# A change to a kernel

A Trainium2 kernel in raw Bass. Each change is traced through the code before it is run; then its result is given, and at the end why.

## The inputs

From the reference program:

~~~python
D_MODEL = 1024
BATCH = 1
SEQ = 256
DEPTH = 2
PLE_DIM = 256
Q_BLOCK = 128
RNN_WIDTH = 512
RNN_BLOCKS = 8
CONV_WIDTH = 4
LRU_C = 8.0
DSA_HEADS = 8
DSA_HEAD_DIM = 64
IDX_HEADS = 4
IDX_DIM = 64
DSA_TOPK_MAX = 256
MLA_HEADS = 16
MLA_Q_LORA = 512
MLA_KV_LORA = 256
MLA_NOPE = 64
MLA_ROPE = 32
MLA_V = 64
ROPE_BASE = 10000.0
D_FF = 4 * D_MODEL
DN_ALPHA = (2 * DEPTH) ** 0.25
DN_BETA = (8 * DEPTH) ** -0.25
LN_EPS = 1e-5
RMS_EPS = 1e-6
N_EVEN = (DEPTH + 1) // 2
N_ODD = DEPTH // 2
EVEN_SPLITS = (RNN_WIDTH, RNN_WIDTH, DSA_HEADS * DSA_HEAD_DIM, DSA_HEAD_DIM, DSA_HEAD_DIM,
               IDX_HEADS * IDX_DIM, IDX_DIM, IDX_HEADS)
EVEN_IN = sum(EVEN_SPLITS)
EVEN_MIX = RNN_WIDTH + DSA_HEADS * DSA_HEAD_DIM
MLA_DOWN = MLA_Q_LORA + MLA_KV_LORA + MLA_ROPE
MLA_MIX = MLA_HEADS * MLA_V
MIX_WIDTH = D_MODEL // 2
RET_HEAD_DIM = 128
RET_HEADS = MIX_WIDTH // RET_HEAD_DIM
RET_CHUNK = 128
RWKV_HEAD_DIM = 64
RWKV_HEADS = MIX_WIDTH // RWKV_HEAD_DIM
AAA_LORA = 64
def setup_inputs(seed=0):
    out = dict(first_inputs(seed))
    for name, value in second_inputs(seed + 1).items():
        if name != "x":
            out[name + "_2"] = value
    return out
def setup_inputs(seed=0):
    import zlib
    import numpy as np
    out = dict(_drawn_inputs(seed))
    spreads = {}
    factors = {'hy_conv_b': 5.038,
     'hy_ga_b': 8.0,
     'hy_gx_b': 8.0,
     'mla_q_norm': 8.0,
     'mla_kv_norm': 8.0,
     'norm1_g_2': 3.151,
     'norm2_g_2': 3.28,
     'final_norm_g_2': 8.563,
     'b_gate_2': 8.0,
     'ret_gn_g_2': 8.0,
     'rwkv_k_k_2': 32.28,
     'rwkv_k_a_2': 4.115,
     'rwkv_gn_g_2': 31.327,
     'b_router_group_2': 7.672,
     'b_router_expert_2': 14.646}
    for name, (base, spread) in spreads.items():
        noise = np.random.default_rng([zlib.crc32(name.encode()), seed]).standard_normal(out[name].shape)
        drawn = base * np.exp(spread * noise) if base else spread * noise
        out[name] = __import__('jax').numpy.asarray(drawn.astype(out[name].dtype))
    for name, factor in factors.items():
        out[name] = (out[name] * factor).astype(out[name].dtype)
    return out
~~~

## The kernel

This version passes the check below. Parts that the changes do not touch are left out, as marked.

~~~python
import math
from contextlib import ExitStack
import numpy as np
import concourse.bass as bass
from concourse import mybir
from concourse.alu_op_type import AluOpType as ALU
ACT = mybir.ActivationFunctionType
AX = mybir.AxisListType
F32 = mybir.dt.float32
I32 = mybir.dt.int32
P = 128
D = 1024
KT = D // P
S = 256
TT = S // P
# ... lines 16 to 38 left out
SLOTS = 4
SLOT = 4096
BANKS = 4
# ... lines 42 to 100 left out
for _l in range(DEPTH):
    for _n in ("ln1_g", "ln1_b", "ln2_g", "ln2_b"):
        VECTORS.append((f"{_n}{_l}", KT, _n, _l))
# ... lines 104 to 107 left out
for _l in range(DEPTH):
    VECTORS += [(f"norm1_g{_l}", KT, "norm1_g_2", _l), (f"norm2_g{_l}", KT, "norm2_g_2", _l),
                (f"b_ada{_l}", 48, "b_ada_2", _l), (f"b_gate{_l}", 24, "b_gate_2", _l),
                (f"ret_gn{_l}", 4, "ret_gn_g_2", _l), (f"mu{_l}", 14, "rwkv_mu_2", _l),
                (f"w0{_l}", 4, "rwkv_w0_2", _l), (f"a0{_l}", 4, "rwkv_a0_2", _l),
                (f"k_k{_l}", 4, "rwkv_k_k_2", _l), (f"k_a{_l}", 4, "rwkv_k_a_2", _l),
                (f"r_k{_l}", 4, "rwkv_r_k_2", _l), (f"rw_gn{_l}", 4, "rwkv_gn_g_2", _l)]
    VECTORS += [(f"cw{_l}{i}", 4, "conv_w_2", (_l, i)) for i in range(3)]
# ... lines 116 to 120 left out
STREAM = [("hy_in", (0, 1), 2), ("hy_out", (2, 3), 1)]
for _l in range(DEPTH):
    if _l == 1:
        STREAM += [("mla_down", (0, 1), 1), ("mla_uq", (2, 3), 1), ("mla_ukv", (0,), 1), ("mla_out", (2, 3), 1)]
    STREAM += [(f"ple_proj{_l}", (1,), 1), (f"mlp{_l}", (0, 1, 2, 3), 4), (f"ple_gate{_l}", (0, 1), 1)]
for _l in range(DEPTH):
    STREAM += [(f"mid_even{_l}", (2,), 11), (f"mid_odd{_l}", (3,), 10), (f"w_o_tail{_l}", (0,), 1)]
# ... lines 128 to 133 left out
for _l in range(DEPTH):
    for _c in range(MOE_CHUNKS):
        _s = CHUNK_SLOTS[_c % N_CHUNK_SLOTS]
        _uses[_s] += 1
        CHUNK_AT[_l, _c] = (_s, 16 * _uses[_s])
BANK_USES = [("x_in", 4), ("hy_kv", 2), ("dsa_v", 1), ("idx", 4), ("hy_xr", 2), ("hy_yr0", 1), ("rg_gates", 4),
# ... lines 140 to 148 stand in the diff
                  (f"mx{_l}", 8)]
    for _j in range(15):
        BANK_USES += [(f"step{_l}_{_j}", 1)]
        if 5 <= _j < 9:
            BANK_USES += [(f"rot{_l}_{_j - 5}", 1)]
        if _j == 10:
            BANK_USES += [(f"ret_v{_l}", 2)]
        if _j == 11:
            BANK_USES += [(f"ret_k{_l}", 1)]
        if _j == 12:
            BANK_USES += [(f"ret_s{_l}", 2)]
        if _j == 13:
            BANK_USES += [(f"ret_state{_l}", 1)]
    BANK_USES += [(f"turn{_l}", 4), (f"lev{_l}_0", 12), (f"lev{_l}_1", 12), (f"lev{_l}_2", 8), (f"ret_y{_l}", 2),
                  (f"nrr{_l}_0", 6), (f"ret_t{_l}", 2), (f"nrr{_l}_1", 6), (f"rec{_l}_0", 4), (f"rec{_l}_1", 3),
                  (f"rw_t{_l}", 1), (f"rconst{_l}", 1), (f"rw_u{_l}", 1),
                  (f"raw{_l}", 1), (f"sq_sum{_l}", 1), (f"logits{_l}", 1), (f"tok{_l}", 4)]
    BANK_USES += [(f"{_n}{_l}", 1) for _n in (("over", "rw_row", "places"), ("places", "over", "rw_row"))[_l]]
BANK_USES += [("x_out", 4)]
# ... lines 168 to 171 left out
BANK_AT, _n = {}, 0
for _name, _k in BANK_USES:
    BANK_AT[_name] = _n
# ... lines 175 to 187 left out
def filled(n, i=0):
    return i + (n // BANKS + 1)
def emptied(n, i=0):
    return i + n // BANKS
# ... lines 192 to 201 left out
def build(nc, a, out):
    with ExitStack() as ctx:
# ... lines 204 to 212 left out
        R = sb("R", [P, KT, S])
        SQ = sb("SQ", [P, KT, S])
        POOL_CD = sb("PRGT", [P, 80, S])
        PR, GTYB = POOL_CD[:, 0:IN_TILES, :], POOL_CD[:, IN_TILES:IN_TILES + 36, :]
        GT, YB = GTYB[:, 0:24, :], GTYB[:, 24:36, :]
        stat = sb("stat", [P, 2, S])
        pin = sb("pin", [P, 2, S])
        pT = sb("pT", [P, 2, S])
# ... lines 221 to 227 left out
        cosT, sinT = pin[:, 0, :], pin[:, 1, :]
        posi = pT[:, 1, :].bitcast(I32)
        bank = [ctx.enter_context(nc.psum_tensor(f"bank{b}", [P, 512], F32)) for b in range(8)]
        acc = bank[4:8]
        cw_dram = nc.dram_tensor("expert_weights", (DEPTH, N_EXP, S), F32).ap()
        def C(name):
            o, w = CONST_AT[name]
            return const[:, o:o + w]
# ... lines 236 to 238 left out
        def bk(n):
            return bank[n % BANKS]
        def two(ap):
            return ap.rearrange("p (a b) -> p a b", a=2)
        def flat(ap):
            return ap.rearrange("p a b -> p (a b)")
        def bcast(ap, n):
            return ap.unsqueeze(1).to_broadcast([ap.shape[0], n, ap.shape[1]])
        names = [
            "inputs_loaded", "x_loaded", "p_loaded", "small_loaded", "pos_loaded",
            "lam_abs", "lam_log", "lam_ready", "conv_taps", "conv_done", "rg_input", "decay_tanh", "decay_den", "decay_sqrt", "gelu_in", "gelu_sig", "rec_done", "part_full", "part_read",
            "dsa_max", "dsa_exp", "dsa_sum", "dsa_probs", "probs_turned", "probs_read", "att_full", "att_read",
# ... lines 251 to 260 left out
        sems = {n: ctx.enter_context(nc.semaphore(n)) for n in names}
        bank_full = [ctx.enter_context(nc.semaphore(f"bank_full{b}")) for b in range(BANKS)]
        dense_full = [ctx.enter_context(nc.semaphore(f"dense_full{b}")) for b in range(BANKS)]
        dense_read = [ctx.enter_context(nc.semaphore(f"dense_read{b}")) for b in range(BANKS)]
        bank_read = [ctx.enter_context(nc.semaphore(f"bank_read{b}")) for b in range(BANKS)]
        slot_full = [ctx.enter_context(nc.semaphore(f"slot_full{s}")) for s in range(SLOTS)]
        chunk_full = [ctx.enter_context(nc.semaphore(f"chunk_full{s}")) for s in range(N_CHUNK_SLOTS)]
        spill = [{n: ctx.enter_context(nc.semaphore(f"{n}_{l}")) for n in
                  ("spill_stored", "spill_cw", "spill_slot0", "spill_slot1", "spill_slot2", "spill_full", "spill_read", "spill_turned", "spill_x", "spill_sig", "spill_gated",
                   "spill_h", "spill_down")} for l in range(DEPTH)]
# ... lines 271 to 277 stand in the diff
        RELU = flat(GT[:, 4:12, :]).rearrange("p (h c) -> p h c", h=IDX_H)
        VI = GT[:, 12:13, :]
        TAP = (SQ[:, 0:4, :], SQ[:, 4:8, :], R[:, 4:8, :])
        MIX = YB[:, 0:8, :]
        QH = PR[:, 0:16, :]
        KH = GT[:, 0:16, :]
        VH = PR[:, 16:24, :]
        CQ = PR[:, 24:30, :]
        KRAW = PR[:, 30, :]
        KROT = PR[:, 31, :]
        QRAW, QSIN, QCOS = R[:, 0:4, :], R[:, 4:8, :], hT[:, 0:4, :]
# ... lines 289 to 291 left out
        ADA_N = 6 * D // 2
# ... lines 293 to 301 left out
        QD_, QI_ = R[:, 0:4, :], R[:, 4:8, :]
        WIN, ROWS, PART = flat(R[:, 0:2, :]), R[:, 0, :], R[:, 1, :]
        M16, X16 = (R[:, q, :].rearrange("p (g j) -> p g j", j=16) for q in (2, 3))
# ... lines 305 to 309 left out
        SIG, STATE, SQR = R[:, 4:8, :], flat(PR[:, 0:2, :]), flat(PR[:, 2:4, :])
# ... lines 311 to 313 left out
        RK = [flat(R[:, 4:8, :]), flat(PR[:, 8:12, :])]
        YC, YSQ = [flat(PR[:, 12 + 2 * c:14 + 2 * c, :]) for c in range(TT)], flat(SC[:, 24:26, :])
        S1 = flat(pT[:, :, :])
        flag = sb("flag", [1, 1], I32)
        XS, YE = flat(R[:, 0:4, :]), flat(R[:, 4:8, :])
# ... lines 319 to 331 left out
        def _(sp):
            L = Count()
            released = [None] * SLOTS
            down = [0]
            def stream(name, srcs, per_bank, between=None):
                slots = SLOT_AT[name]
                times = [t for n_, _, t in STREAM if n_ == name][0]
                def body(i):
                    for j, (s, u) in enumerate(slots):
                        kind, k, stride = per_bank[j]
                        if isinstance(i, int):
                            if released[s]:
                                sp.wait_ge(*released[s])
# ... lines 345 to 350 left out
                        for dst, src in srcs(i, j):
                            sp.dma_start(dst, src).then_inc(slot_full[s], 16)
# ... lines 353 to 361 left out
                for j, (s, _) in enumerate(slots):
# ... lines 363 to 366 left out
                    else:
                        released[s] = (sems["down_done"], down[0] + k + 1 + stride * (times - 1))
# ... lines 369 to 379 left out
            sp.dma_start(R[:].rearrange("p (t k) s -> p t (k s)", t=TT), a["x"][0].rearrange("(t p) d -> p t d", p=P)).then_inc(sems["x_loaded"], 16)
# ... lines 381 to 391 left out
            for s, n in ((0, BANK_AT["hy_yr1"]), (1, BANK_AT["hy_q"] + 1)):
                released[s] = (bank_full[n % BANKS], filled(n))
            lin8("hy_out", a["hy_w_out"][0])
            def mlp(l):
                w1, w2 = a["mlp_w1"][l], a["mlp_w2"][l]
                nm = f"mlp{l}"
# ... lines 398 to 417 left out
            def ple_proj(l):
                stream(f"ple_proj{l}", lambda i, j: [(ring[1][:, 0:2048].rearrange("p (k n) -> p k n", k=2),
                                                      a["ple_w_proj"][l].rearrange("(k p) n -> p k n", p=P))],
# ... lines 421 to 427 stand in the diff
            mlp(0)
            wd = a["mla_w_down"][0]
            stream("mla_down", lambda i, j: [
                (ring[j][:].rearrange("p (k n) -> p k n", k=KT)[:, :, 0:(512, 288)[j]],
                 wd[:, j * 512:(512, 800)[j]].rearrange("(k p) n -> p k n", p=P))], [("bank", 1, 1), ("bank", 3, 1)])
            uq = a["mla_w_uq"][0]
# ... lines 434 to 444 stand in the diff
            mlp(1)
            sp.wait_ge(bank_full[(BANK_AT["ple_proj1"] + 3) % BANKS], filled(BANK_AT["ple_proj1"] + 3))
            sp.dma_start(posi, a["positions_2"].to_broadcast([P, S])).then_inc(sems["pos_loaded"], 16)
            for l in range(DEPTH):
                def weights(q):
                    s = 3 if q in (17, 19) or (q % 2 and q < 17) else 2
                    if q < 2:
                        sp.wait_ge(*released[s])
# ... lines 453 to 455 left out
                    if q < 10:
                        c = 512 * BLOCK_ORDER[q]
                        src, dst = a["w_in_2"][l][:, c:c + 512], ring[s][:, :].rearrange("p (k n) -> p k n", k=KT)
                    elif q == 10:
                        src, dst = a["w_in_2"][l][:, 5120:5376], ring[s][:, 0:2048].rearrange("p (k n) -> p k n", k=KT)
                    elif q < 17:
                        c = 512 * (q - 11)
                        src, dst = a["w_gate_2"][l][:, c:c + 512], ring[s][:, :].rearrange("p (k n) -> p k n", k=KT)
                    elif q < 20:
                        src, dst = a["w_branch_2"][l, (2, 0, 1)[q - 17]], ring[s][:, :].rearrange("p (k n) -> p k n", k=4)
                    else:
                        src, dst = a["w_o_2"][l][:, 0:512], ring[s][:, :].rearrange("p (k n) -> p k n", k=KT)
                    sp.dma_start(dst, src.rearrange("(k p) n -> p k n", p=P)).then_inc(slot_full[s], 16)
# ... lines 469 to 511 left out
                for c in range(MOE_CHUNKS - N_CHUNK_SLOTS, MOE_CHUNKS):
                    s, _ = CHUNK_AT[l, c]
                    if s < SLOTS:
                        released[s] = (sems["chunk_used"], c0 + c + 1)
# ... lines 516 to 535 left out
            sp.dma_start(out[0].rearrange("(t p) d -> p t d", p=P), R[:].rearrange("p (t k) s -> p t (k s)", t=TT)).then_inc(sems["out_stored"], 16)
            sp.wait_ge(sems["out_stored"], 16)
        @block.tensor
        def _(pe):
# ... lines 540 to 542 left out
            def mul(o, lhsT, rhs, first=True, last=True, **kw):
                return mm(o, lhsT=lhsT, rhs=rhs, start=first, stop=last, **kw)
# ... lines 545 to 547 left out
            def pair(n, lhs, rhs, K, i=0, w=S, rows=slice(0, P), ready=None):
                pe.wait_ge(bank_read[n % BANKS], emptied(n, i))
# ... lines 550 to 579 left out
            def norm_of_sum(last_ready):
# ... lines 581 to 585 left out
                add_up(TOTAL, tiles_of(R, 3), False, True).then_inc(sems["norm_sum"], 1)
# ... lines 587 to 627 left out
            for j, (c_twice, c_once) in enumerate(((0, 128), (384, 256))):
                n = n0 + j
                pe.wait_ge(bank_read[n % BANKS], emptied(n))
# ... lines 631 to 638 left out
            pe.wait_ge(bank_read[n % BANKS], emptied(n))
# ... lines 640 to 649 left out
            for h in range(IDX_H):
                pe.wait_ge(bank_read[(n0 + h) % BANKS], emptied(n0 + h))
# ... lines 652 to 663 left out
            for g in range(2):
                for j in range(2):
                    n = n0 + 2 * g + j
                    pe.wait_ge(bank_read[n % BANKS], emptied(n))
# ... lines 668 to 678 left out
            def attention(name, pairs, done, q, k, v, ahead=None, beside=None):
                n0 = BANK_AT[name]
                def logits(hp):
                    for h in range(2):
                        n = n0 + 2 * hp + h
                        pe.wait_ge(bank_read[n % BANKS], emptied(n))
# ... lines 685 to 687 left out
                def turn(hp):
                    pe.wait_ge(sems["dsa_probs"], done + hp + 1)
                    for h in range(2):
                        if done + hp:
                            pe.wait_ge(sems["probs_read"], 2 * (done + hp) + h - 1)
                        for c in range(3):
                            ins = nc.tensor.transpose(acc[h][:, c * P:(c + 1) * P],
                                                      LG[:, hp % 3, h, c * P:(c + 1) * P], C("ident"))
                        ins.then_inc(sems["probs_turned"], 1)
                def output(hp):
# ... lines 698 to 705 stand in the diff
                        mul(o[hs, 0:S], v(hp, h, 0), PTB[:, hp % 2, h, 0:S], True, False, skip_group_check=True)
                        ins = mul(o[hs, P:S], v(hp, h, 1), PTB[:, hp % 2, h, S:S + P], False, True, skip_group_check=True)
                    ins.then_inc(sems["att_full"], 1)
                for hp in range(3):
                    logits(hp)
                if ahead:
                    ahead()
# ... lines 713 to 720 left out
            def lin_out(name, done, pairs):
                pe.wait_ge(sems["att_read"], done + pairs)
                lin8(name, lambda k: MIX[:, k, :])
            def hy_out_half(j, o, tiles, fresh):
                s, u = SLOT_AT["hy_out"][j // 2]
# ... lines 726 to 734 left out
            def rec_parts():
                pe.wait_ge(sems["rec_done"], 1)
                for j in (2, 3):
                    hy_out_half(j, acc[j], REC, True).then_inc(sems["part_full"], 1)
            def rec_held(hp):
                if hp in (1, 2):
                    n = BANK_AT["hy_out"] + hp - 1
                    pe.wait_ge(bank_read[n % BANKS], emptied(n))
                    hy_out_half(hp - 1, bk(n), REC, True)
            def hy_out_rest():
                pe.wait_ge(sems["att_read"], 4)
                for j in range(4):
                    n = BANK_AT["hy_out"] + j
                    if j >= 2:
                        pe.wait_ge(bank_read[n % BANKS], emptied(n))
# ... lines 750 to 768 stand in the diff
                         lambda k: pT[:, k, :], 2)
                pe.wait_ge(sems["norm_var"], L.seen["norm_var"])
                nm = f"mlp{l}"
# ... lines 772 to 794 left out
                for q in range(3):
                    pe.wait_ge(bank_read[(a0 + q) % BANKS], emptied(a0 + q))
# ... lines 797 to 802 left out
                for q in range(3):
                    pe.wait_ge(bank_read[(a0 + q) % BANKS], filled(a0 + q))
                    pe.wait_ge(bank_read[(t0 + q) % BANKS], emptied(t0 + q))
                    for j in range(4):
                        ins = nc.tensor.transpose(bk(t0 + q)[:, j * P:(j + 1) * P],
                                                  ADA_ROW[:, q * 512 + j * P:q * 512 + (j + 1) * P], C("ident"))
                    ins.then_inc(bank_full[(t0 + q) % BANKS], 1)
            pe.wait_ge(bank_read[(BANK_AT["dsa_v"]) % BANKS], filled(BANK_AT["dsa_v"]))
            attention("dsa", 4, 0, lambda hp, h, tt: PR[64 * h:64 * h + 64, Q0 + hp, tt * P:(tt + 1) * P],
                      lambda hp, h: PR[64 * h:64 * h + 64, KD, :], lambda hp, h, kt: vi(kt, 0, 64), rec_parts, rec_held)
            turn_p(0)
            hy_out_rest()
            ffn_and_ple(0, "hy_out")
            n0 = BANK_AT["mla_down"]
# ... lines 817 to 825 left out
            pe.wait_ge(bank_read[(n0 + 3) % BANKS], emptied(n0 + 3))
# ... lines 827 to 833 left out
            def side_by_side(n, w, lhs, rhs, K, ready=None):
                pe.wait_ge(bank_read[n % BANKS], emptied(n))
# ... lines 836 to 842 left out
            def q_columns(head, c0, c1):
                b, h = divmod(head, 8)
                return lambda k: slot(SLOT_AT["mla_uq"][b][0], 4, 768)[:, k, 96 * h + c0:96 * h + c1]
            def q_rope(b):
                side_by_side(BANK_AT["mla_qr"] + b, ROPE, lambda i, k: q_columns(8 * b + i, 64, 96)(k), lambda k: CQ[:, k, :], 4,
                             ready if b == 0 else None)
            def q_nope(j):
                side_by_side(BANK_AT["mla_qr"] + 2 if j == 0 else BANK_AT["mla_uq"] + j - 1, NOPE,
                             lambda i, k: q_columns(4 * j + i, 0, 64)(k), lambda k: CQ[:, k, :], 4)
            for b, (s, u) in enumerate(SLOT_AT["mla_uq"]):
# ... lines 853 to 855 left out
            n0 = BANK_AT["mla_rope"]
            pe.wait_ge(bank_read[(BANK_AT["mla_down"] + 3) % BANKS], filled(BANK_AT["mla_down"] + 3))
            pe.wait_ge(bank_read[n0 % BANKS], emptied(n0))
            mul(bk(n0)[64:96, 0:S], C("swap_rope")[64:96, 64:96], KRAW[64:96, :]).then_inc(bank_full[n0 % BANKS], 1)
            for b in range(2):
                n, raw = n0 + 1 + b, BANK_AT["mla_qr"] + b
                pe.wait_ge(bank_read[raw % BANKS], filled(raw))
                pe.wait_ge(bank_read[n % BANKS], emptied(n))
# ... lines 864 to 868 left out
            pe.wait_ge(slot_full[s], loaded(u))
            W = slot(s, 2, 2048)
            for j in range(4):
# ... lines 872 to 894 stand in the diff
            L.nxt("norm_out", KT)
            for l in range(DEPTH):
                rms_norm_presummed(3 * l, 3 - l)
                ready = normed(KT)
                done = [0]
                def dense_half(i):
# ... lines 901 to 910 left out
                    elif p < OUT_PAIR:
# ... lines 912 to 921 left out
                    else:
                        j = (p - OUT_PAIR) % 2
                        q, K, first, s = 20, KT, j == 0, 2 if p < OUT_PAIR + 2 else 0
                        rhs = lambda k: R[:, k, :]
# ... lines 926 to 928 left out
                    if h == 0:
                        if first:
                            if s == 0:
                                u = SLOT_AT[f"w_o_tail{l}"][0][1]
                            elif q < 17:
# ... lines 934 to 949 left out
                def use(n):
                    pe.wait_ge(bank_read[n % BANKS], emptied(n))
# ... lines 952 to 955 left out
                        ins = nc.tensor.transpose(o[:, m * P:(m + 1) * P], src(m), C("ident"))
# ... lines 957 to 1202 left out
                    nc.tensor.transpose(o[:, tt * 36:(tt + 1) * 36], LOGT[0:36, tt * P:(tt + 1) * P], C("ident")[0:36, 0:36])
# ... lines 1204 to 1213 left out
                pe.wait_ge(bank_read[n % BANKS], emptied(n))
# ... lines 1215 to 1219 left out
                pe.wait_ge(bank_read[n % BANKS], emptied(n))
# ... lines 1221 to 1268 left out
                    ins = nc.tensor.transpose(o[0:N_EXP, tt * P:(tt + 1) * P], sm[:, W3 + tt * 32:W3 + (tt + 1) * 32], C("ident"))
# ... lines 1270 to 1293 left out
                        ins = nc.tensor.transpose(bank[1][:, tt * P:(tt + 1) * P], sel(SELW, g, tt), C("ident"))
# ... lines 1295 to 1338 left out
            for j in range(4):
                q, tt = j // 2, j % 2
                pe.wait_ge(bank_read[(n0 + j) % BANKS], emptied(n0 + j))
# ... lines 1342 to 1354 left out
        def _(dve):
            L = Count()
            v = nc.vector
            def copy_out(n, dst, src=None):
                dve.wait_ge(bank_full[n % BANKS], filled(n))
                v.tensor_copy(dst, bk(n)[:, :] if src is None else src).then_inc(bank_read[n % BANKS], 1)
# ... lines 1361 to 1364 left out
            def layer_norm(wait=True):
                mean, var = stat[:, 0, :], stat[:, 1, :]
                dve.wait_ge(sems["norm_sum"], L.nxt("norm_sum"))
                v.tensor_scalar(mean, acc[3][:, 0:S], 1.0 / D, None, ALU.mult).then_inc(sems["norm_mean"], 1)
# ... lines 1369 to 1372 left out
                v.scalar_tensor_tensor(var, acc[2][:, 0:S], 1.0 / D, var, ALU.mult, ALU.subtract).then_inc(sems["vec_chain"], 1)
# ... lines 1374 to 1376 left out
                for k in range(KT):
                    if k % 2 == 0:
                        dve.wait_ge(sems["norm_centered"], L.nxt("norm_centered"))
                    v.tensor_tensor(R[:, k, :], R[:, k, :], stat[:, 1, :], ALU.mult).then_inc(sems["norm_scaled"], 1)
                if wait:
                    dve.wait_ge(sems["norm_out"], L.nxt("norm_out", KT))
            def rms_norm(src, dst, K):
                L.nxt("norm_sum")
                inverse()
                for k in range(K):
                    v.tensor_tensor(dst[:, k, :], src[:, k, :], stat[:, 1, :], ALU.mult).then_inc(sems["norm_scaled"], 1)
# ... lines 1388 to 1445 left out
            def recurrence(part):
# ... lines 1447 to 1459 left out
                if part == 2:
                    for c in range(4):
                        v.tensor_tensor_scan(PR[:, XC + c, :], R[:, 4 + c, :], PR[:, IG + c, :], 0.0, ALU.mult, ALU.add).then_inc(sems["vec_chain"], 1)
# ... lines 1463 to 1468 left out
            def attention(name, pairs, done, scale, slopes=None):
                n0 = BANK_AT[name]
                def masked_max(hp):
                    p_ = 4 * (hp % 2)
                    if hp >= 3:
                        dve.wait_ge(sems["probs_turned"], 2 * (done + hp - 2))
# ... lines 1475 to 1487 left out
                    for tt in range(TT):
                        v.tensor_reduce(sm[:, MX + p_ + 2 * tt:MX + p_ + 2 * tt + 2], LG[:, hp % 3, :, KEYS[tt]], AX.X, ALU.max).then_inc(
# ... lines 1490 to 1492 left out
                def inverse_sum(hp):
                    p_ = 4 * (hp % 2)
                    dve.wait_ge(sems["dsa_exp"], done + hp + 1)
# ... lines 1496 to 1500 left out
                for hp in range(pairs):
# ... lines 1502 to 1504 left out
                    if slopes and hp == 2:
                        dve.wait_ge(sems["part_read"], 2)
# ... lines 1507 to 1570 left out
            out_and_norm("hy_out")
            ffn_and_ple(0)
            n0 = BANK_AT["mla_down"]
            for j in range(3):
                copy_out(n0 + j, flat(CQ[:, 2 * j:2 * j + 2, :]))
            for m in range(n0, n0 + 3):
                dve.wait_ge(bank_read[m % BANKS], filled(m))
            rms_norm(CQ[:, 0:4, :], CQ[:, 0:4, :], 4)
            dve.wait_ge(bank_full[(n0 + 3) % BANKS], filled(n0 + 3))
            v.tensor_copy(KRAW[64:96, :], bk(n0 + 3)[64:96, 0:S]).then_inc(bank_read[(n0 + 3) % BANKS], 1)
            rms_norm(CQ[:, 4:6, :], CQ[:, 4:6, :], 2)
            r0 = BANK_AT["mla_rope"]
            for b in range(2):
                n = BANK_AT["mla_qr"] + b
# ... lines 1585 to 1603 left out
                rows, to = slice(32 * g, 32 * g + 32), (slice(64, 96), slice(32, 64))[g % 2]
                v.tensor_tensor(QH[to, g::4, :], QCOS[rows, :, :], QSIN[rows, :, :], ALU.add).then_inc(sems["q_roped"], 1)
            for j in (1, 3):
                n = BANK_AT["mla_k"] + j
# ... lines 1608 to 1615 stand in the diff
                    dve.wait_ge(sems["vec_chain"], L.up())
                    nm = f"norm{1 if g == GA1 else 2}_g{l}"
                    ins = v.tensor_tensor(sm[:, g:g + 8], sm[:, g:g + 8], V_(nm), ALU.mult)
# ... lines 1619 to 1626 left out
            out_and_norm("mla_out")
            ffn_and_ple(1)
            def rotary_tables():
                dve.wait_ge(sems["pos_loaded"], 16)
                ang, red, tmp = R[:, 0, :], R[:, 1, :], R[:, 2, :]
# ... lines 1632 to 1635 left out
                for q, (dst, shift) in enumerate(((sinT, 0.0), (cosT, 0.25))):
# ... lines 1637 to 1649 left out
                    v.tensor_scalar(dst[:, :], red, -3.1415925, None, ALU.max).then_inc(sems["rot_in"], 1)
# ... lines 1651 to 1654 left out
            for l in range(DEPTH):
# ... lines 1656 to 1824 left out
                def head_norm(n, dst, sq, H, eps, name):
# ... lines 1826 to 1838 left out
                    v.tensor_tensor(hd(dst), hd(dst), var.unsqueeze(2).to_broadcast([P, H, W]), ALU.mult).then_inc(sems[name], 1)
# ... lines 1840 to 1901 left out
                def branch(p0, i):
                    for j in range(4):
# ... lines 1904 to 1908 left out
                        if i == 2:
                            v.tensor_tensor(r_, g_, acc[b][:, :], ALU.mult).then_inc(dense_read[b], 1)
                            evicted(p0 + j)
                            continue
                        v.tensor_tensor(g_, g_, acc[b][:, :], ALU.mult).then_inc(dense_read[b], 1)
# ... lines 1914 to 2076 left out
        def _(act):
            L = Count()
            f = nc.scalar.activation
            def copy_out(n, dst, src=None):
                act.wait_ge(bank_full[n % BANKS], filled(n))
                f(dst, bk(n)[:, :] if src is None else src, ACT.Copy).then_inc(bank_read[n % BANKS], 1)
            def scaled(dst, src, K, gain, bias):
                for k in range(K):
                    b = 0.0 if bias is None else bias[:, k:k + 1]
                    act.wait_ge(sems["norm_scaled"], L.nxt("norm_scaled"))
                    f(dst[:, k, :], src[:, k, :], ACT.Identity, bias=b, scale=gain[:, k:k + 1]).then_inc(sems["norm_out"], 1)
            def finish_norm(dst, K, gain, bias, width=D):
                act.wait_ge(sems["norm_sum"], L.nxt("norm_sum"))
                f(stat[:, 1, :], acc[3][:, 0:S], ACT.Sqrt, bias=C("eps"), scale=1.0 / width).then_inc(sems["norm_std"], 1)
# ... lines 2091 to 2127 left out
            copy_out(BANK_AT["hy_yr0"], flat(PR[:, YR:YR + 2, :]))
            g0 = BANK_AT["rg_gates"]
            for g, (dst, b) in enumerate(((RG, "ga_b"), (IG, "gx_b"))):
                for j in range(2):
                    n = g0 + 2 * g + j
                    act.wait_ge(bank_full[n % BANKS], filled(n))
                    for h in range(2):
                        ins = f(PR[:, dst + 2 * j + h, :], bk(n)[:, h * S:(h + 1) * S], ACT.Sigmoid,
                                bias=V_(b)[:, 2 * j + h:2 * j + h + 1])
                    ins.then_inc(bank_read[n % BANKS], 1)
            th, den = flat(PR[:, RG:RG + 4, :]), flat(R[:, 4:8, :])
# ... lines 2139 to 2147 left out
            copy_out(BANK_AT["hy_yr1"], flat(PR[:, YR + 2:YR + 4, :]))
            act.wait_ge(sems["decay_den"], 1)
            f(th, th, ACT.Sqrt).then_inc(sems["decay_sqrt"], 1)
            copy_out(BANK_AT["hy_q"], flat(PR[:, Q0:Q0 + 2, :]))
            z = flat(R[:, 0:4, :])
            act.wait_ge(sems["gelu_in"], L.nxt("gelu_in"))
            f(z, z, ACT.Sigmoid, scale=2 * math.sqrt(2 / math.pi)).then_inc(sems["gelu_sig"], 1)
            copy_out(BANK_AT["hy_q"] + 1, flat(PR[:, Q0 + 2:Q0 + 4, :]))
            def attention(pairs, done, scale, mix0):
                def exponents(hp):
                    p_ = 4 * (hp % 2)
                    act.wait_ge(sems["dsa_max"], done + hp + 1)
                    for tt in range(TT):
                        for h in range(2):
                            lg, j = LG[:, hp % 3, h, KEYS[tt]], p_ + 2 * tt + h
                            ins = f(lg, lg, ACT.Exp, bias=sm[:, NB + j:NB + j + 1], scale=scale, accum_out=sm[:, RS + j:RS + j + 1])
                    ins.then_inc(sems["dsa_exp"], 1)
                def turned(hp):
                    if hp >= 2:
                        act.wait_ge(sems["att_full"], done + hp - 1)
                    for h in range(2):
                        act.wait_ge(sems["probs_turned"], 2 * (done + hp) + h + 1)
                        f(PTB[:, hp % 2, h, :], acc[h][:, 0:N_KEYS], ACT.Copy).then_inc(sems["probs_read"], 1)
                def output(hp):
                    act.wait_ge(sems["att_full"], done + hp + 1)
                    f(MIX[:, mix0 + hp, :], acc[2 + hp % 2][:, 0:S], ACT.Copy).then_inc(sems["att_read"], 1)
                exponents(0)
# ... lines 2175 to 2191 stand in the diff
                layer_norm(hT, f"ln1_g{l}", f"ln1_b{l}", lambda q: act.wait_ge(bank_read[(m0 + q) % BANKS], filled(m0 + q)),
                           lambda: ple(0, 1))
                ple(2, 3)
                n0 = BANK_AT[f"mlp{l}"]
# ... lines 2196 to 2207 left out
                def square(j):
                    act.wait_ge(sems["norm_in"], L.nxt("norm_in"))
                    f(flat(SQ[:, 2 * j:2 * j + 2, :]), flat(R[:, 2 * j:2 * j + 2, :]), ACT.Square).then_inc(sems["norm_sq"], 1)
                def ada_row(q):
                    copy_out(BANK_AT[f"ada{l}"] + q, ADA_ROW[:, q * 512:(q + 1) * 512])
# ... lines 2213 to 2223 left out
            n0 = BANK_AT["mla_down"]
            squares(CQ[:, 0:6, :], 6, lambda q: act.wait_ge(bank_read[(n0 + q) % BANKS], filled(n0 + q)))
            finish_norm(CQ[:, 0:4, :], 4, V_("q_norm"), None, QL)
            finish_norm(CQ[:, 4:6, :], 2, V_("kv_norm"), None, KVL)
            for b in range(2):
                copy_out(BANK_AT["mla_qr"] + b, flat(QRAW[:, 2 * b:2 * b + 2, :]))
            def both_halves(n, dst, j):
                act.wait_ge(bank_full[n % BANKS], filled(n))
                f(dst[0:64, 4 * j:4 * j + 4:2, :], two(bk(n)[0:64, :]), ACT.Copy)
                f(dst[64:P, 4 * j + 1:4 * j + 4:2, :], two(bk(n)[64:P, :]), ACT.Copy).then_inc(bank_read[n % BANKS], 1)
            both_halves(BANK_AT["mla_qr"] + 2, QH, 0)
            for j in range(1, 4):
                both_halves(BANK_AT["mla_uq"] + j - 1, QH, j)
            act.wait_ge(sems["kr_rope"], 2)
            for rows, first in ((slice(64, 96), 0), (slice(32, 64), 1)):
# ... lines 2239 to 2246 stand in the diff
                m0 = 48 * l
                if l:
                    squares(xT, KT, lambda q: act.wait_ge(sems["x_new_layer"], L.nxt("x_new_layer")), 3)
# ... lines 2250 to 2255 left out
                def evict(p):
                    b, full = pair_after(l, p)
                    act.wait_ge(dense_full[b], full)
                    if p < N_IN_PAIRS:
                        f(flat(PR[:, in_tiles(p), :]), acc[b][:, :], ACT.Copy).then_inc(dense_read[b], 1)
                        return
                    m0_ = 2 * (p - N_IN_PAIRS)
                    for h in range(2):
                        ins = f(GT[:, m0_ + h, :], acc[b][:, h * S:(h + 1) * S], ACT.Sigmoid, bias=V_(f"b_gate{l}")[:, m0_ + h:m0_ + h + 1])
# ... lines 2265 to 2285 left out
                for j in range(2):
                    copy_out(l0 + 4 + j, flat(GG[:, 2 * j:2 * j + 2, :]))
# ... lines 2288 to 2369 left out
                f(stat[:, 1, :], bk(n)[:, 0:S], ACT.Sqrt, bias=C("eps"), scale=1.0 / D).then_inc(bank_read[n % BANKS], 1)
                act.wait_ge(sems["route_rstd"], l + 1)
                for q in range(4):
# ... lines 2373 to 2375 left out
                    f(HTOK[:, tt * D:(tt + 1) * D].rearrange("p (a j) -> p j a", a=8)[:, d0 * 16:(d0 + 4) * 16, :],
                      bk(n)[:, :].rearrange("p (j a) -> p j a", a=8), ACT.Copy, scale=sm[:, RSTD + tt:RSTD + tt + 1]).then_inc(
# ... lines 2378 to 2390 left out
                for g in range(N_ROUND):
# ... lines 2392 to 2398 left out
                    f(HE, bank[0][:, :], ACT.Copy).then_inc(sems["ht_read"], 1)
                    act.wait_ge(sems["chunk_used"], product_done(l, g, 2))
                    f(YE[:, 512:1024], bank[3][:, :], ACT.Copy).then_inc(sems["y_read_a"], 1)
# ... lines 2402 to 2418 left out
        def _(pool):
# ... lines 2420 to 2424 left out
            for c in range(4):
                dst = PR[:, XC + c, :]
# ... lines 2427 to 2446 left out
            def probabilities(hp, done):
                p_ = 4 * (hp % 2)
                pool.wait_ge(sems["dsa_sum"], done + hp + 1)
# ... lines 2450 to 2455 left out
            def center(sq):
                pool.wait_ge(sems["norm_mean"], L.nxt("norm_mean"))
                pool.wait_ge(sems["norm_sq"], sq + 4)
                for q in range(4):
                    nc.gpsimd.tensor_tensor(both(q, R), both(q, R), bcast(stat[:, 0, :], 2), ALU.subtract).then_inc(sems["norm_centered"], 1)
# ... lines 2461 to 2492 left out
            for l in range(DEPTH):
# ... lines 2494 to 2501 left out
                with nc.gpsimd.If(nc.gpsimd.value_load(flag[0:1, 0:1], min_val=0, max_val=2 * S) > 0):
                    nc.gpsimd.dma_start(cw_dram[l], pT[0:N_EXP, 0, :]).then_inc(spill[l]["spill_stored"], 16)
# ... lines 2504 to 2541 left out
~~~

## The check

Each version is built for the chip and then run in the instruction-level simulator with its race detector on. The run must end, and the outputs must be finite and agree with the reference within bounds. A version can fail by a data race, a semaphore race, a deadlock, NaN or inf, wrong values, a read of memory that it has not written, or a refusal by the build. The simulator fills memory that was never written with NaN and refuses most reads of bytes that still belong to an earlier tile.

## Change 1, to the kernel above

~~~diff
--- before.py
+++ after.py
@@ -140,9 +140,9 @@
              ("hy_yr1", 1), ("hy_q", 2), ("dsa", 4 * 2)]
 for _l in range(DEPTH):
     if _l == 1:
-        BANK_USES += [("mla_down", 4), ("mla_qr", 3), ("mla_rope", 3), ("mla_uq", 3), ("mla_k", 4), ("mla_v", 4),
+        BANK_USES += [("mla_down", 4), ("mla_qr", 3), ("mla_rope", 3), ("mla_uq", 3), ("mla_k", 4), ("mla_v", 2),
                       ("mla", 8 * 2)]
-    BANK_USES += [(f"p_in{_l}", 1), (("hy_out", "mla_out")[_l], 4), (f"ple_proj{_l}", 4), (f"mlp{_l}", 16),
+    BANK_USES += [(f"p_in{_l}", 2), (("hy_out", "mla_out")[_l], 4), (f"ple_proj{_l}", 4), (f"mlp{_l}", 16),
                   (f"ple_gate{_l}", 4), (f"ada{_l}", 3), (f"ada_t{_l}", 3)]
 for _l in range(DEPTH):
     BANK_USES += [(f"lora{_l}", 6), (f"kk_sum{_l}", 2), (f"rw_v{_l}", 2), (f"bonus{_l}", 2), (f"rw_bk{_l}", 2),
@@ -271,7 +271,7 @@
         block = ctx.enter_context(nc.Block())
         XR, YR, Q0, KD, IQ, IK = 0, 4, 8, 12, 13, 15
         XC, RG, IG = 16, 20, 24
-        LG = flat(PR[:, 28:37, :]).rearrange("p (b h c) -> p b h c", b=3, h=2)
+        LG = flat(PR[:, 30:39, :]).rearrange("p (b h c) -> p b h c", b=3, h=2)
         PTB = flat(SQ[:, 0:6, :]).rearrange("p (b h c) -> p b h c", b=2, h=2)
         ADM = flat(GT[:, 0:2, :])[:, 0:N_KEYS]
         ISC = flat(GT[:, 2:4, :])[:, 0:N_KEYS]
@@ -421,7 +421,8 @@
                        [("bank", 3, 1)])
             def load_p(l):
                 if l:
-                    sp.wait_ge(bank_full[(BANK_AT[f"p_in{l - 1}"]) % BANKS], filled(BANK_AT[f"p_in{l - 1}"]))
+                    n = BANK_AT[f"p_in{l - 1}"] + 1
+                    sp.wait_ge(bank_full[n % BANKS], filled(n))
                 sp.dma_start(pin[:], a["p"][l, 0].rearrange("(t p) f -> p t f", p=P)).then_inc(sems["p_loaded"], 16)
             load_p(0)
             ple_proj(0)
@@ -434,11 +435,10 @@
             stream("mla_uq", lambda i, j: [(ring[2 + j][:, 0:3072].rearrange("p (k n) -> p k n", k=4),
                                             uq[:, j * 768:(j + 1) * 768].rearrange("(k p) n -> p k n", p=P))],
                    [("bank", 0, 1), ("bank", 2, 1)])
-            n_v = BANK_AT["mla_v"] + 3
             sp.wait_ge(*released[0])
             sp.dma_start(ring[0][:].rearrange("p (k n) -> p k n", k=2),
                          a["mla_w_ukv"][0].rearrange("(k p) n -> p k n", p=P)).then_inc(slot_full[0], 16)
-            released[0] = (bank_full[n_v % BANKS], n_v // BANKS + 1)
+            released[0] = (sems["part_full"], 4)
             lin8("mla_out", a["mla_w_out"][0])
             load_p(1)
             ple_proj(1)
@@ -698,8 +698,10 @@
                     o = acc[2 + hp % 2]
                     if done + hp >= 2:
                         pe.wait_ge(sems["att_read"], done + hp - 1)
-                    elif ahead:
+                    else:
                         pe.wait_ge(sems["part_read"], hp + 1)
+                    if done and hp == 0:
+                        pe.wait_ge(sems["part_read"], 4)
                     for h in range(2):
                         pe.wait_ge(sems["probs_read"], 2 * (done + hp) + h + 1)
                         hs = slice(64 * h, 64 * h + 64)
@@ -750,19 +752,19 @@
                     hy_out_half(j, bk(n), ATT, j >= 2).then_inc(bank_full[n % BANKS], 1)
             def turn_p(l):
                 pe.wait_ge(sems["p_loaded"], L.nxt("p_loaded", 16))
-                n = BANK_AT[f"p_in{l}"]
-                pe.wait_ge(bank_read[n % BANKS], emptied(n))
                 for f in range(2):
+                    n = BANK_AT[f"p_in{l}"] + f
+                    pe.wait_ge(bank_read[n % BANKS], emptied(n))
                     for tt in range(TT):
-                        ins = nc.tensor.transpose(bk(n)[:, f * S + tt * P:f * S + (tt + 1) * P],
-                                                  pin[:, tt, f * P:(f + 1) * P], C("ident"))
-                ins.then_inc(bank_full[n % BANKS], 1)
+                        ins = nc.tensor.transpose(bk(n)[:, tt * P:(tt + 1) * P], pin[:, tt, f * P:(f + 1) * P], C("ident"))
+                    ins.then_inc(bank_full[n % BANKS], 1)
             def ffn_and_ple(l, mixer):
                 last = BANK_AT[mixer] + 3
                 norm_of_sum((bank_read[last % BANKS], filled(last)))
                 s, u = SLOT_AT[f"ple_proj{l}"][0]
                 pe.wait_ge(slot_full[s], loaded(u))
-                pe.wait_ge(bank_read[(BANK_AT[f"p_in{l}"]) % BANKS], filled(BANK_AT[f"p_in{l}"]))
+                for n in (BANK_AT[f"p_in{l}"], BANK_AT[f"p_in{l}"] + 1):
+                    pe.wait_ge(bank_read[n % BANKS], filled(n))
                 W = slot(s, 2, D)
                 for j in range(4):
                     pair(BANK_AT[f"ple_proj{l}"] + j, lambda h, k: W[:, k, (2 * j + h) * P:(2 * j + h + 1) * P],
@@ -872,23 +874,29 @@
                 side_by_side(BANK_AT["mla_k"] + j, NOPE, lambda i, k: W[:, k, (4 * j + i) * P:(4 * j + i) * P + 64],
                              lambda k: CQ[:, 4 + k, :], 2)
             Wv = W.rearrange("p k (h c) -> p k h c", h=MLA_H)
-            for tt in range(TT):
+            def values(o, tt, j):
+                for k in range(2):
+                    ins = mul(o[:, :], CQ[:, 4 + k, tt * P:(tt + 1) * P], Wv[:, k, 8 * j:8 * j + 8, 64:128], k == 0, k == 1)
+                return ins
+            for j in range(2):
+                n = BANK_AT["mla_v"] + j
+                pe.wait_ge(bank_read[n % BANKS], emptied(n))
+                values(bk(n), 0, j).then_inc(bank_full[n % BANKS], 1)
+            def later_values():
+                pe.wait_ge(sems["att_read"], 4)
                 for j in range(2):
-                    n = BANK_AT["mla_v"] + 2 * tt + j
-                    pe.wait_ge(bank_read[n % BANKS], emptied(n))
-                    for k in range(2):
-                        ins = mul(bk(n)[:, :], CQ[:, 4 + k, tt * P:(tt + 1) * P], Wv[:, k, 8 * j:8 * j + 8, 64:128],
-                                  k == 0, k == 1)
-                    ins.then_inc(bank_full[n % BANKS], 1)
+                    values(acc[2 + j], 1, j).then_inc(sems["part_full"], 1)
             pe.wait_ge(sems["q_roped"], L.nxt("q_roped", 4))
             pe.wait_ge(sems["kr_spread"], L.nxt("kr_spread", 2))
             pe.wait_ge(sems["heads_zeroed"], 2)
-            for m in range(BANK_AT["mla_v"], BANK_AT["mla_v"] + 4):
+            for m in range(BANK_AT["mla_k"], BANK_AT["mla_k"] + 4):
+                pe.wait_ge(bank_read[m % BANKS], filled(m))
+            for m in range(BANK_AT["mla_v"], BANK_AT["mla_v"] + 2):
                 pe.wait_ge(bank_read[m % BANKS], filled(m))
             vh = flat(VH)
             attention("mla", 8, 4, lambda hp, h, tt: QH[0:(96, P)[h], 2 * hp + h, tt * P:(tt + 1) * P],
                       lambda hp, h: KH[0:(96, P)[h], 2 * hp + h, :],
-                      lambda hp, h, kt: vh[:, kt * D + (2 * hp + h) * 64:kt * D + (2 * hp + h + 1) * 64])
+                      lambda hp, h, kt: vh[:, kt * D + (2 * hp + h) * 64:kt * D + (2 * hp + h + 1) * 64], later_values)
             turn_p(1)
             lin_out("mla_out", 4, 8)
             ffn_and_ple(1, "mla_out")
@@ -1608,8 +1616,7 @@
                 dve.wait_ge(bank_full[n % BANKS], filled(n))
                 v.tensor_copy(KH[0:64, 4 * j:4 * j + 4:2, :], two(bk(n)[0:64, :]))
                 v.tensor_copy(KH[64:P, 4 * j + 1:4 * j + 4:2, :], two(bk(n)[64:P, :])).then_inc(bank_read[n % BANKS], 1)
-            for q in (1, 3):
-                copy_out(BANK_AT["mla_v"] + q, flat(VH)[:, q * 512:(q + 1) * 512])
+            copy_out(BANK_AT["mla_v"] + 1, flat(VH)[:, 512:1024])
             def gains(l):
                 for g, o in ((GA1, 8), (GA2, 32)):
                     v.tensor_scalar(sm[:, g:g + 8], mod[:, 48 * l + o:48 * l + o + 8], 1.0, None, ALU.add).then_inc(sems["vec_chain"], 1)
@@ -2175,17 +2182,20 @@
                 for hp in range(pairs):
                     if hp + 1 < pairs:
                         exponents(hp + 1)
-                    if done == 0 and hp == 0:
+                    if hp == 0:
                         for j in range(2):
-                            act.wait_ge(sems["part_full"], j + 1)
-                            f(flat(R[:, 4 + 2 * j:6 + 2 * j, :]), acc[2 + j][:, :], ACT.Copy).then_inc(sems["part_read"], 1)
+                            act.wait_ge(sems["part_full"], j + (3 if done else 1))
+                            dst = flat(VH)[:, 1024 + 512 * j:1536 + 512 * j] if done else flat(R[:, 4 + 2 * j:6 + 2 * j, :])
+                            f(dst, acc[2 + j][:, :], ACT.Copy).then_inc(sems["part_read"], 1)
                     turned(hp)
                     if hp:
                         output(hp - 1)
                 output(pairs - 1)
             def ffn_and_ple(l):
                 m0 = BANK_AT[("hy_out", "mla_out")[l]]
-                copy_out(BANK_AT[f"p_in{l}"], flat(pT[:, :, :]))
+                for c in range(2):
+                    n = BANK_AT[f"p_in{l}"] + c
+                    copy_out(n, pT[:, c, :], bk(n)[:, 0:S])
                 def ple(*js):
                     for j in js:
                         copy_out(BANK_AT[f"ple_proj{l}"] + j, flat(EP[:, 2 * j:2 * j + 2, :]))
@@ -2239,8 +2249,7 @@
                 f(KH[rows, first::2, :], KROT[rows, :].unsqueeze(1).to_broadcast([32, MLA_H // 2, S]), ACT.Copy).then_inc(sems["kr_spread"], 1)
             for j in (0, 2):
                 both_halves(BANK_AT["mla_k"] + j, KH, j)
-            for q in (0, 2):
-                copy_out(BANK_AT["mla_v"] + q, flat(VH)[:, q * 512:(q + 1) * 512])
+            copy_out(BANK_AT["mla_v"], flat(VH)[:, 0:512])
             attention(8, 4, (NOPE + ROPE) ** -0.5, 0)
             ffn_and_ple(1)
             for l in range(DEPTH):
~~~

### Trace

1. The diff, in order.
 - `BANK_USES`: `mla_v` goes from 4 to 2, and each `p_in` from 1 to 2.
 - `LG` moves from PR tiles 28..36 to 30..38.
 - `load_p` waits for the second `p_in` bank.
 - SP: slot 0 after `mla_ukv` is released by `part_full` 4, and `n_v` is removed.
 - PE `output`: `elif ahead` becomes `else`, plus a wait for `part_read` 4.
 - PE `turn_p`: two banks, one per f; `ffn_and_ple` waits for both.
 - PE: tt=0 values go to ring banks, and tt=1 values to `acc[2]`, `acc[3]` through `later_values`. Waits on `mla_k` reads are added.
 - DVE and ACT: one `mla_v` copy each instead of two. ACT copies the tt=1 halves inside attention and copies `p_in` in two parts.

2. Bank numbering. The list gives `x_in` 0-3, `hy_kv` 4-5, `dsa_v` 6, `idx` 7-10, `hy_xr` 11-12, `hy_yr0` 13, `rg_gates` 14-17, `hy_yr1` 18, `hy_q` 19-20, `dsa` 21-28. Then `p_in0` is 29-30 (was 29), `hy_out` 31-34 (was 30-33), `ple_proj0` 35-38, `mlp0` 39-54, `ple_gate0` 55-58, `ada0` 59-61, `ada_t0` 62-64. Next come `mla_down` 65-68, `mla_qr` 69-71, `mla_rope` 72-74, `mla_uq` 75-77, `mla_k` 78-81, `mla_v` 82-83, `mla` 84-99, `p_in1` 100-101, `mla_out` 102-105. Before, `mla_out` was also 102, so the literal `bank[0]`, `bank[1]`, `bank[3]` of the later routing keep their meaning. Between `hy_out` and `mla_k` every index moves by one, which keeps relative bank order.

3. Held banks. `rec_held` writes `hy_out` early without an eviction. Use 31 is bank 3 and use 32 is bank 0. The uses between are `p_in0` 29 (bank 1) and 30 (bank 2), so neither hits a held bank. `hy_out` 33 (bank 1) and 34 (bank 2) need `emptied` 8 each, which is met by ACT's two copies of `p_in0`. ACT reaches those after its last `output`, which needs nothing of `hy_out_rest`.

4. Can `rec_held(1)` deadlock? It now waits for `bank_read[3]` at 31//4 = 7, so use 27 (`logits(3)`, h=0) must be evicted; before, use 30 only needed use 26. The DVE eviction is in `masked_max(3)`, gated by `probs_turned` 2, that is `turn(0)`. Even if `inverse_sum(2)` stands ahead of it, that needs `exponents(2)`, which ACT issues after `turned(0)` and before `turned(1)`; the `part_read` 2 wait is met in ACT trip 0. None of these needs PE past trip 1. What remains is that PE issues `logits(3)` before `rec_held(1)`. The loop is in lines left out; logits 0 to 2 are issued ahead of it, so trip 0 is the natural place for number 3, but that placement is not printed.

5. `p_in` contents. f=0 and f=1 each write columns 0..255 of their own bank. ACT copies `bk(n)[:, 0:S]` to `pT[:, c, :]`, the same layout that the flat copy gave. `load_p(1)` waits for use 30, bank 2, at 8; the Trainium skill states that matmuls finish in program order, so the f=0 reads of `pin` are also over. PE waits for both reads before `ple_proj`.

6. `LG` range. 9 tiles × 256 = 2304 = 3·2·384, so the shape holds. `w_in_2` columns reach 5376 = 42 tiles, consistent with PR holding 38. Tiles 30 and 31 are KRAW and KROT. PE's swap read KRAW earlier, and PE waits for `kr_spread` 2 before any logits, so DVE's first LG write comes after both. Tiles 28 and 29 (CQ[4], CQ[5]) are now outside LG, which is needed because `later_values` reads `CQ[:, 4 + k, ...]` while DVE may be filling LG. In the dsa phase, printed names end at IG = 24..27. Whether an omitted alias is live in tiles 37 and 38 is not visible.

7. The late values. Are `acc[2]` and `acc[3]` free? PE waits for `att_read` 4, so all four dsa outputs were read. The MLA norms also read `acc[3]` in `finish_norm` on ACT; ACT's `mla_v` copy is later in that FIFO, and PE waits for it through `bank_read` 82. DVE's copy of use 83 likewise follows its earlier norms. Each late product fills 512 fp32, exactly one bank, with start at k=0 and stop at k=1.

8. The matching reads. ACT waits `part_full` 3 and 4, as dsa left it at 2, and writes flat VH 1024..1535 and 1536..2047. Attention reads `kt * D + head * 64` with D = 1024, so tt=1 heads 0-7 and 8-15 are at those places. `output(0)` waits `att_read` 3 and `part_read` 4, covering both the VH halves and the reuse of `acc[2]`. `output(1)` on `acc[3]` follows in PE order.

9. Does ACT's new wait close a cycle? ACT runs `exponents(0)` and `exponents(1)`, then waits `part_full` 3. PE runs logits 0, 1, 2, then `later_values`. Logits 2 use 88 and 89, needing 84 and 85 read by DVE's `masked_max(0)`, which needs nothing from ACT's late copy. PE then proceeds, so that suspicion is closed.

10. Removed waits. Waiting on four `mla_v` reads used to imply the `mla_k` reads, being the same banks in turn. By their banks alone two now would not; the added loop over `mla_k` 78-81 waits for all four directly, both KH halves included. `mla` 84 and 85 follow `mla_k` 80 and 81, while 86 and 87 follow `mla_v`.

11. Slot 0. Its next printed loader is `mlp(1)`; `ple_proj1` takes slot 1 and `mla_out` slots 2 and 3. With `part_full` 4, the last matmul reading `Wv` is complete before the reload. PE reaches `later_values` without that reload. `else` in `output` for done+hp < 2 only occurs in dsa, which passes `rec_parts`, so it waits as before.

12. Weighing. No fault follows from the printed lines. The riskiest new access is the late read of CQ and slot 0 during attention, closed by `LG = flat(PR[:, 30:39, :])` and `released[0] = (sems["part_full"], 4)`. The remaining doubts are an unseen alias in PR 37-38 and the unseen position of `logits(3)` relative to `rec_held(1)`. The forecast is a pass.

Verdict before the run: it passes the check (chance of passing: 80 in 100).

### Result

The version passed the check. It also gave the right result on a Trainium2 chip.

## Why change 1 passed

A near version failed with a data race:

~~~text
RaceCondition: Single-core race (core 0)
WRITE(PRGT) without proper synchronization with prior op READ(PRGT) which is PE instruction #1209, but this WRITE is only synchronized with PE instructions through #1197.
Prior Instruction I-2046 :  PE Matmult out=[dt.float32@bank7_set:[[512, 128], [1, 512]]] in=[dt.float32@ring01_set+3136:[[8192, 128], [128, 8], [1, 64]], dt.float32@PRGT_set+7552:[[20480, 128], [1, 128]]] start_tensor_calc=False stop_tensor_calc=True tile_size=(128, 128) tile_position=(0, 0)  update:S[part_full]++1
[cut]
~~~

From that version to this one (the hunks that bear on the fault; 5 others are left out):

~~~diff
--- before.py
+++ after.py
@@ -272,5 +272,5 @@
         XR, YR, Q0, KD, IQ, IK = 0, 4, 8, 12, 13, 15
         XC, RG, IG = 16, 20, 24
-        LG = flat(PR[:, 28:37, :]).rearrange("p (b h c) -> p b h c", b=3, h=2)
+        LG = flat(PR[:, 30:39, :]).rearrange("p (b h c) -> p b h c", b=3, h=2)
         PTB = flat(SQ[:, 0:6, :]).rearrange("p (b h c) -> p b h c", b=2, h=2)
         ADM = flat(GT[:, 0:2, :])[:, 0:N_KEYS]
~~~

The riskiest move is the second half of the MLA values. `later_values` now runs after logits 0 to 2 and still reads `CQ[:, 4 + k, ...]`, which is PR tiles 28 and 29. The line that keeps this right is `LG = flat(PR[:, 30:39, :])`.

In the near version LG began at tile 28, and its first block of 768 elements covered tiles 28 to 30. The message names the PE read at PRGT offset 7552. 7552 / 256 = 29.5, so it is tile 29 from column 128: k=1, tt=1. The output `bank7` is `acc[3]`, and ring offset 3136 = 2048 + 8·128 + 64 is head 8, so j=1. The writer's instruction is cut; likely it is a write into LG block 0, by ACT's `exponents(0)`, which needs only the first logits from PE.

The rule comes from the message and the code: a write must be ordered behind the earlier read of its bytes. In the kernel before the change, LG also began at 28, but PE issued all four value products before any logits, so the write followed them.

The `p_in` split is separate from this race; it puts `mla_out` back at use 102.

The trace in hindsight. Step 6 decided it: tiles 28 and 29 "are now outside LG, which is needed because `later_values` reads" them; the read in the near version's message is of tile 29, while for the write the printed part names only PRGT. Bank uses 29 to 105, the 7 and 8 waits and the VH offsets recount as written. Step 4 left open where `logits(3)` stands relative to `rec_held(1)`, and step 6 left open an alias in tiles 37 and 38; both rest on left-out lines. The pass shows no deadlock and no reported race there in the simulator. The correct chip run shows that this run ended right, not that every timing would.

To carry over. When matrix products are moved past the start of a later phase, list every operand they still read and check that no buffer of that phase overlays those tiles, or that its first write waits for the moved products.
